# A change to a kernel

A Trainium2 kernel in raw Bass. Each change is traced through the code before it is run; then its result is given, and at the end why.

## The inputs

From the reference program:

~~~python
D_MODEL = 1024
BATCH = 1
SEQ = 256
DEPTH = 1
DEC_BATCH = 1
DEC_SEQ = 1024
PAST_LEN = 128
D_MIX = D_MODEL
POOL_WIDTH = D_MIX // 2
POOL_WINDOWS = (2, 4, 8, 16)
POOL_GROUP = POOL_WIDTH // len(POOL_WINDOWS)
MLSTM_WIDTH = D_MIX - POOL_WIDTH
MLSTM_HEADS = 4
MLSTM_HEAD_DIM = MLSTM_WIDTH // MLSTM_HEADS
CHUNK = 128
N_GATE_COLS = 4 * MLSTM_HEADS
OFF_POOL = 0
OFF_Q = OFF_POOL + POOL_WIDTH
OFF_K = OFF_Q + MLSTM_WIDTH
OFF_V = OFF_K + MLSTM_WIDTH
OFF_O = OFF_V + MLSTM_WIDTH
OFF_G = OFF_O + MLSTM_WIDTH
P_IN = OFF_G + N_GATE_COLS
N_GROUPS = 4
EXPERTS_PER_GROUP = 8
N_EXPERTS = N_GROUPS * EXPERTS_PER_GROUP
TOP_K_INNER = 2
D_EXPERT = D_MODEL // 2
MOE_BLOCK = 128
EPS = 1e-6
kernel_name = "hymba_pool_mlstm_hmoe_encoder"
_drawn_inputs = setup_inputs
def setup_inputs(seed: int = 0) -> dict:
    key = jax.random.key(seed)
    ks = jax.random.split(key, 20)
    f32 = jnp.float32
    nrm = lambda k, shape, s: jax.random.normal(k, shape, f32) * s
    H = MLSTM_HEADS
    i_bias = nrm(ks[6], (DEPTH, 2 * H), 0.1)
    f_bias = jnp.tile(jnp.linspace(3.0, 6.0, H, dtype=f32), 2)[None, :] + nrm(ks[7], (DEPTH, 2 * H), 0.1)
    return {
        "x_prompt": nrm(ks[0], (BATCH, SEQ, D_MODEL), 1.0),
        "x_sample": nrm(ks[1], (DEC_BATCH, DEC_SEQ, D_MODEL), 1.0),
        "norm1_g": 1.0 + nrm(ks[2], (DEPTH, D_MODEL), 0.05),
        "w_in": nrm(ks[3], (DEPTH, D_MODEL, P_IN), D_MODEL ** -0.5),
        "pool_w": nrm(ks[4], (DEPTH, len(POOL_WINDOWS), POOL_GROUP, POOL_GROUP), POOL_GROUP ** -0.5),
        "pool_scale": 1.0 + nrm(ks[5], (DEPTH, POOL_WIDTH), 0.1),
        "gate_b": jnp.concatenate([i_bias, f_bias], axis=-1),
        "head_norm_g": 1.0 + nrm(ks[8], (DEPTH, MLSTM_WIDTH), 0.05),
        "w_out": nrm(ks[9], (DEPTH, D_MIX, D_MODEL), D_MIX ** -0.5),
        "norm2_g": 1.0 + nrm(ks[10], (DEPTH, D_MODEL), 0.05),
        "router_group_w": nrm(ks[11], (DEPTH, D_MODEL, N_GROUPS), D_MODEL ** -0.5),
        "router_group_b": nrm(ks[12], (DEPTH, N_GROUPS), 0.01),
        "router_expert_w": nrm(ks[13], (DEPTH, D_MODEL, N_GROUPS, EXPERTS_PER_GROUP), D_MODEL ** -0.5),
        "router_expert_b": nrm(ks[14], (DEPTH, N_GROUPS, EXPERTS_PER_GROUP), 0.01),
        "expert_w_gate": nrm(ks[15], (DEPTH, N_EXPERTS, D_MODEL, D_EXPERT), D_MODEL ** -0.5),
        "expert_w_up": nrm(ks[16], (DEPTH, N_EXPERTS, D_MODEL, D_EXPERT), D_MODEL ** -0.5),
        "expert_w_down": nrm(ks[17], (DEPTH, N_EXPERTS, D_EXPERT, D_MODEL), D_EXPERT ** -0.5),
        "final_norm_g": 1.0 + nrm(ks[18], (D_MODEL,), 0.05),
    }
def setup_inputs(seed=0):
    import zlib
    import numpy as np
    out = dict(_drawn_inputs(seed))
    spreads = {}
    factors = {'router_group_b': 3.399, 'router_expert_b': 3.554}
    for name, (base, spread) in spreads.items():
        noise = np.random.default_rng([zlib.crc32(name.encode()), seed]).standard_normal(out[name].shape)
        drawn = base * np.exp(spread * noise) if base else spread * noise
        out[name] = __import__('jax').numpy.asarray(drawn.astype(out[name].dtype))
    for name, factor in factors.items():
        out[name] = (out[name] * factor).astype(out[name].dtype)
    return out
~~~

## The kernel

This version passes the check below. Parts that the changes do not touch are left out, as marked.

~~~python
from contextlib import ExitStack
import numpy as np
import concourse.bass as bass
from concourse import mybir
F32 = mybir.dt.float32
F32R = mybir.dt.float32r
BF16 = mybir.dt.bfloat16
I32 = mybir.dt.int32
ALU = mybir.AluOpType
ACT = mybir.ActivationFunctionType
AX = mybir.AxisListType
P = 128
KB = 1024
EPS = 1e-6
MASKED = -1e30
def build(nc, x_prompt, x_sample, norm1_g, w_in, pool_w, pool_scale, gate_b, head_norm_g, w_out,
          norm2_g, router_group_w, router_group_b, router_expert_w, router_expert_b,
          expert_w_gate, expert_w_up, expert_w_down, final_norm_g, y_prompt, y_sample):
    S0, D = x_prompt.shape[1:]
    S1 = x_sample.shape[1]
    T = S0 + S1
    NT = T // P
    C0 = S0 // P
    KD = D // P
    NG = pool_w.shape[1]
    WINDOWS = (2, 4, 8, 16)
    H = head_norm_g.shape[1] // P
    PW, MW = NG * P, H * P
    GR = router_group_w.shape[2]
    EPG = router_expert_w.shape[3]
    E = GR * EPG
    F = expert_w_gate.shape[3]
    KF = F // P
    NL = GR + E
    CAP = T
# ... lines 36 to 38 left out
    xn2_dram = nc.dram_tensor("xn2_scratch", (2 * T, D), F32).ap()
    w_dram = nc.dram_tensor("entry_weights", (2 * T, 1), F32).ap()
    y_dram = nc.dram_tensor("expert_rows", (2 * T, D), F32).ap()
    list_dram = nc.dram_tensor("row_lists", (CAP * E, 1), I32).ap()
    pooled_dram = nc.dram_tensor("pooledT", (PW, T), F32).ap()
    ogate_dram = nc.dram_tensor("ogateT", (MW, T), F32).ap()
    rows_dram = nc.dram_tensor("gate_rows", (NT, H // 2, 4, 2, P), F32).ap()
    units_dram = nc.dram_tensor("mlstm_units", (NT, H // 2, P, 5, 2, P), F32).ap()
    def tokens(t, a, b):
        return (a[0, t * P:(t + 1) * P, :] if t < C0 else b[0, (t - C0) * P:(t - C0 + 1) * P, :])
    base = (nc.sbuf_base + 63) // 64 * 64
    top = [base]
    def at(name, off, shape, dt):
        return nc.alloc_sbuf_tensor_at(name, shape, dt, offset=off)
    def const(name, shape, dt=F32):
        size = int(np.prod(shape[1:])) * (2 if dt == BF16 else 4)
        off = top[0]
        top[0] += (size + 31) // 32 * 32
        return at(name, off, shape, dt)
    ident = const("ident", [P, P])
    laterb = const("laterb", [P, P], BF16)
    onesb = const("onesb", [P, P], BF16)
# ... lines 61 to 67 stand in the diff
    hgain = const("hgain", [P, H])
    gbias = const("gbias", [64, 2])
    rw = const("rw", [P, KD, NL])
    rbias = const("rbias", [P, NL])
    g2_cols = const("g2_cols", [P, KD])
    ramp_i = const("ramp_i", [P, 2 * E], I32)
    ramp = const("ramp", [P, E])
    ebase = const("ebase", [P, E])
    rowval = const("rowval", [P, 2, NT], I32)
    epsc = const("epsc", [P, 1])
    onec = const("onec", [P, 1])
    cols = const("cols", [P, NT, 3, 8])
    decay = const("decay", [P, 8, NT])
    stat = const("stat", [P, 4, NT])
    hstat = const("hstat", [P, 2, NT, H])
    slot_i = const("slot_i", [P, NT, 2], I32)
    entry = const("entry", [P, NT, 2], I32)
    swapped = const("swapped", [P, NT])
    turn_sizes = const("turn_sizes", [P, 2])
    ROWS = top[0]
    inter_rows = const("inter_rows", [P, T])
    negm_rows = const("negm_rows", [P, T])
    mixf = at("mixf", ROWS, [P, 2, KD, P], F32)
    rt = at("rt", ROWS + 8 * KB, [P, 512], F32)
    sentinel = at("sentinel", ROWS, [80, E * CAP // 80], I32)
    slot_ramp_i = at("slot_ramp_i", ROWS + 8 * KB, [P, P + 1], I32)
    mprev = const("mprev", [64, NT])
    mlast = const("mlast", [64, NT])
    rgs = const("rgs", [P, NT, GR])
    rd21 = const("rd21", [P, NT])
    wts = const("wts", [P, 4, NT])
    chosen = const("chosen", [P, NT, E], BF16)
    half_steps = const("half_steps", [1, 4], I32)
    R0 = (top[0] + 63) // 64 * 64
    X0 = R0
    xT_hi = at("xT_hi", X0, [P, KD, T], F32R)
    xT_lo = at("xT_lo", X0 + 40 * KB, [P, KD, T], F32R)
# ... lines 105 to 109 left out
    qT = at("qT", Q0, [P, H, T], F32)
    kT = at("kT", Q0 + 20 * KB, [P, H, T], F32)
# ... lines 112 to 122 left out
    g_i, g_f, g_e, g_b, g_m = (at(n, A0 + 5 * KB * i, [64, T], F32)
# ... lines 124 to 136 left out
    WGT_F, QI_F, WGT_B, QI_B, KEY_B = range(5)
    stages = [[(at(f"stage{i}", off, [P, 5, 2, P], F32), 0, 5)] for i, off in enumerate((V0, ROWS, ROWS2, W_ST))]
    stages.append([(at("stage4a", V0 + 5 * KB, [P, 3, 2, P], F32), 0, 3), (at("stage4b", W_ST + 5 * KB, [P, 2, 2, P], F32), 3, 5)])
    def stage_part(st, j):
        tile, first, _ = next(x for x in stages[st] if x[1] <= j < x[2])
        return tile[:, j - first, :, :]
    N_FAR = 4
    first_units = at("first_units", X0 + 40 * KB, [P, KD, T], F32)
    units = [at(f"units{i}", Q0 + 6 * KB * i if i < 3 else V0, [P, H // 2, 6, P], F32) for i in range(4)]
    def unit_part(n, j):
        pair, idx = j % H // 2, 2 * (j // H) + j % 2
        if n < N_FAR:
            t = 2 * n + pair
            return first_units[:, idx, t * P:(t + 1) * P]
        return units[(n - N_FAR) % 4][:, pair, idx, :]
# ... lines 152 to 164 stand in the diff
    sq_c = at("sq_c", X0 + 36 * KB, [P, D], F32)
    assert c_off[0] <= END - 4 * NT * D
    m_off = [X0]
    def mbuf(name, shape, dt=F32):
        off = m_off[0]
        m_off[0] += (int(np.prod(shape[1:])) * 4 + 31) // 32 * 32
        return at(name, off, shape, dt)
    NST, NRG = 12, 6
    gx = mbuf("gx", [P, 2, D])
    yo = mbuf("yo", [P, 2, D])
    sg = mbuf("sg", [P, F])
    hh = mbuf("hh", [P, F])
    e_st = mbuf("e_st", [P, NST, 2, 512])
    e_hi = mbuf("e_hi", [P, NRG, 2, 512], F32R)
    e_lo = mbuf("e_lo", [P, NRG, 2, 512], F32R)
# ... lines 180 to 183 left out
    rows_to = mbuf("rows_to", [P, NT * E + 1], I32)
    row_of = mbuf("row_of", [P, 2], I32)
    row_to = mbuf("row_to", [P, 2], I32)
# ... lines 187 to 201 left out
    psum = nc.alloc_psum_tensor("psum", [P, 8, 512], F32)
# ... lines 203 to 205 left out
    with ctx:
# ... lines 207 to 245 left out
        chosen_done, route_done, rank_ready, slots_done, totals_ready, totals_read, wexp_done = (
            sem(n) for n in ("chosen_done", "route_done", "rank_ready", "slots_done", "totals_ready", "totals_read", "wexp_done"))
        e_load = [sem(f"e_load{i}") for i in range(NST)]
        first_rows, later_rows = sem("first_rows"), sem("later_rows")
# ... lines 250 to 262 left out
        dve_step, act_step = sem("dve_step"), sem("act_step")
# ... lines 264 to 288 left out
        def bank_free(eng, n):
# ... lines 290 to 292 left out
            if m < NPROJ and proj[m][0] == "g":
                eng.wait_ge(gates_took, proj[m][2] + 1)
            elif m < NPROJ and proj[m][0] == "o":
                eng.wait_ge(ev_full, place["o", proj[m][1] - O, proj[m][2]] + 1)
            elif m < NPROJ:
                eng.wait_ge(act_took, act_results(m + 1))
            else:
                eng.wait_ge(v_took, m - NPROJ + 1)
# ... lines 301 to 348 left out
            return 16 * len(stages[st]) * sum(stage_of(j) == st for j in range(upto))
        def wait(eng, s, value):
            if not isinstance(value, int) or value >= 1:
                eng.wait_ge(s, value)
        def slot_loads(i, b):
            return 8 * i + 16 - 8 * b
        def outs_before(i, b):
            return 8 * i - 8 * b
        def expert_at(i):
            return (i % GR) * EPG + (i // GR) % EPG
        def late_loads(t, last):
            own = 2 if late_slot(t) < NT - N_ADDED else 1
            return 16 * own if late_slot(t) % 2 else 16 * (last + 1 + own)
        def sums_taken(t):
            return NT - N_ADDED + sum(x not in ON_PE for x in range(t + 1))
# ... lines 364 to 370 stand in the diff
                return c, c, c % NRG, 1
            return 12 * i - 4 + c, (8 + c) % NST, (2 + c) % NRG, i + c // 4
        def down_piece(i, c):
            return 12 * i + 4 + c, 4 + c, (4 + c) % NRG, i + 1
        def last_piece(i, c):
            return 12 * i + 8 + c, 8 + c, (2 + c) % NRG, i + 1
        @block.sync
        def _(sp):
            def slice_in(m):
                if m >= 2:
                    sp.wait_ge(wlo_done, m - 1)
                if m == G:
                    sp.wait_ge(gate_zeros, 2)
                    for blk in range(4):
                        c = GATES + H * blk
# ... lines 386 to 393 left out
            sp.dma_start(g1_b[:, :], norm1_g[0:1, :].broadcast_to([P, D])).then_inc(norms_in, 16)
# ... lines 395 to 405 left out
            for dst, src in (
# ... lines 407 to 412 left out
                (rbias[:, 0:GR], router_group_b[0:1, :].broadcast_to([P, GR])),
                (rbias[:, GR:NL], router_expert_b[0:1].rearrange("a g e -> a (g e)").broadcast_to([P, E])),
            ):
                sp.dma_start(dst, src).then_inc(consts_in, 16)
            for m in range(G + 1, NSL - 2):
                slice_in(m)
                for kind, after, ready, rows in ((0, K + 1, rows_ready, negm_rows), (1, Q + 2, inter_done, inter_rows)):
                    if m == after:
                        sp.wait_ge(ready, 1)
                        for d in range(2):
                            for pair in range(H // 2):
                                r = 32 * d + 2 * pair
                                sp.dma_start(rows_dram[:, pair, 2 * d + kind, :, :].rearrange("c h n -> h c n"),
                                             rows[r:r + 2, :].rearrange("h (c n) -> h c n", n=P)).then_inc(rows_out, 16)
            def block_in(i):
# ... lines 428 to 435 left out
                wait(sp, blk_out[st], stage_signals(st, i))
                if st == 4:
                    sp.wait_ge(blk_out[0], stage_signals(0, N_EARLY))
                rows = rows_dram[ck, pair, :, :, :]
                for tile, first, stop in stages[st]:
                    n = min(stop, 4) - first
                    sp.dma_start(tile[:, 0:n, :, :].rearrange("p j h n -> p (j h n)"),
                                 rows[first:first + n, :, :].rearrange("j h n -> (j h n)").unsqueeze(0)
                                 .broadcast_to([P, n * 2 * P])).then_inc(blk_in[st], 16)
# ... lines 445 to 451 left out
            def unit_load(n):
                step, d, ck = unit(n)
                if n >= N_FAR + 4:
                    sp.wait_ge(num_ready, n - 3)
                    wait(sp, kv_ready, states_kept(n - 3))
# ... lines 457 to 526 left out
            sp.dma_start(g2_b[:, :], norm2_g[0:1, :].broadcast_to([P, D])).then_inc(norms_in, 16)
# ... lines 528 to 531 left out
            def pair_in(piece, src):
                number, slot, _, _ = piece
                wait(sp, elo_done, number + 2 - NST)
                sp.dma_start(e_st[:, slot:slot + 2, :, :].rearrange("p s a n -> p (s a n)"), src).then_inc(e_load[slot], 16)
            def gu_in(i, c):
                w = expert_w_up if c // 2 % 2 else expert_w_gate
                kk = 4 * (c // 4)
                pair_in(gu_piece(i, c), w[0, bass.ds(expert_at(i), 1), :, :]
                        .rearrange("a (p k) n -> p (a k) n", k=KD)[:, kk:kk + 4, :].rearrange("p k n -> p (k n)"))
            def down_in(piece, e, c):
                pair_in(piece, expert_w_down[0, bass.ds(expert_at(e), 1), :, :]
# ... lines 543 to 557 left out
            sp.dma_start(rows_to[:, 0:E], blocks[:, 0, :]).then_inc(first_rows, 16)
            for c in range(0, 4, 2):
                gu_in(1, c)
            sp.dma_start(rows_to[:, E:NT * E].rearrange("p (r e) -> p r e", e=E),
# ... lines 562 to 577 left out
            sp.dma_start(gf_b[:, :], final_norm_g.rearrange("(a d) -> a d", a=1).broadcast_to([P, D])).then_inc(norms_in, 16)
# ... lines 579 to 586 left out
            for t in LATE_ORDER:
# ... lines 588 to 590 left out
                sp.dma_start(spare(slot), y_dram[T + t * P:T + (t + 1) * P, :]).then_inc(e_load[slot], 16)
# ... lines 592 to 596 left out
        def _(pool):
# ... lines 598 to 625 left out
            pool.iota(rowval[:, :, :], pattern=[[T, 2], [P, NT]], base=0, channel_multiplier=1).then_inc(consts_done, 1)
            pool.iota(sentinel[:, :], pattern=[[0, E * CAP // 80 // P], [1, P]], base=2 * T,
# ... lines 628 to 637 left out
            pool.tensor_copy(slot_ramp[:, :], slot_ramp_i[:, 0:P]).then_inc(pool_step, 1)
            for i in range(NT):
                pool.tensor_copy(token_parts[:, i, 0:1], slot_ramp_i[:, P:P + 1])
                pool.memset(token_parts[:, i, 1:2], float(P * order[i] - 2 * T)).then_inc(pool_step, 1)
            for part, size in enumerate((float(T), -float(T))):
                pool.memset(turn_sizes[:, part:part + 1], size).then_inc(pool_step, 1)
            pool.wait_ge(pool_step, 21)
            pool.dma_start(list_dram.rearrange("(q n) a -> q (n a)", q=80), sentinel[:, :]).then_inc(table_set, 16)
            for i, (kind, c, s) in enumerate(ring):
                a, n = SEGS[s]
                dram = ogate_dram if kind == "o" else pooled_dram
                pool.wait_ge(ev_full, i + 1)
                pool.dma_start(dram[c * P:(c + 1) * P, a:a + n], ev[:, i % 4, 0:n]).then_inc(ev_out[i % 4], 16)
            pool.wait_ge(table_set, 16)
            for i in range(NB):
                pool.wait_ge(blk_in[stage_of(i)], stage_signals(stage_of(i), i + 1))
                for d, sign in enumerate((1, -1)):
                    logw = stage_part(stage_of(i), WGT_B if d else WGT_F)
                    ins = pool.affine_select(out=logw, in_=logw, compare_op=ALU.is_ge, fill=MASKED, base=0,
# ... lines 657 to 663 stand in the diff
                        in_=entry[:, order[i], k:k + 1], in_offset=None).then_inc(list_out[i % 2], 16)
            for i, t in enumerate(order):
                pool.wait_ge(xn2_done, i + 1)
                for copy in range(2):
                    pool.dma_start(xn2_dram[copy * T + t * P:copy * T + (t + 1) * P, :],
                                   xn2[:, i % 2, :]).then_inc(xn2_out[i % 2], 16)
                if i >= 1:
                    entries_out(i - 1)
            for i in range(2):
                pool.wait_ge(xn2_out[i], 32 * (NT // 2))
# ... lines 674 to 680 stand in the diff
                    pool.tensor_copy(row_of[:, b:b + 1], rows_to[:, bass.ds(i, 1)]).then_inc(row_picked, 1)
                    pool.wait_ge(row_picked, i - 4)
                    pool.sem_inc(pool_past, 1)
                    rows = row_of[:, b:b + 1]
                pool.indirect_dma_start(
                    out=gx[:, b, :], out_offset=None, in_=xn2_dram,
                    in_offset=bass.IndirectOffsetOnAxis(ap=rows, axis=0),
                    bounds_check=2 * T - 1, oob_is_err=False).then_inc(gx_load[b], 16)
            def rows_out(i, b):
                pool.wait_ge(y_left, i + 1)
                pool.wait_ge(y_right, i + 1)
                pool.tensor_copy(row_to[:, b:b + 1], rows_to[:, bass.ds(i, 1)]).then_inc(row_placed, 1)
                pool.wait_ge(row_placed, i + 1)
                pool.sem_inc(pool_past, 1)
                pool.indirect_dma_start(
                    out=y_dram, out_offset=bass.IndirectOffsetOnAxis(ap=row_to[:, b:b + 1], axis=0),
# ... lines 697 to 703 stand in the diff
                    out=w_row[:, b:b + 1], out_offset=None, in_=w_dram,
                    in_offset=bass.IndirectOffsetOnAxis(ap=rows, axis=0),
                    bounds_check=2 * T - 1, oob_is_err=False).then_inc(factor_in[b], 16)
            def add_rows(t):
                pool.dma_start(x1[:, t, :], y_dram[t * P:(t + 1) * P, :], accum_op=ALU.add).then_inc(rows_added[t], 16)
            pool.wait_ge(gx_zero, 1)
# ... lines 710 to 723 stand in the diff
            rows_in(3, 1)
            rows_out(0, 0)
            weights_in(2, 0)
            weights_in(3, 1)
            rows_in(4, 0)
            rows_out(1, 1)
            weights_in(4, 0)
            n_half = load_half_steps(pool)
            with pool.Fori(2, n_half) as j:
                rows_in(2 * j + 1, 1)
                rows_out(2 * j - 2, 0)
                weights_in(2 * j + 1, 1)
                rows_in(2 * j + 2, 0)
                rows_out(2 * j - 1, 1)
                weights_in(2 * j + 2, 0)
# ... lines 739 to 746 left out
            for b in range(2):
                pool.tensor_copy(row_to[:, b:b + 1],
                                 rows_to[:, bass.ds(2 * n_half - 2 + b, 1)]).then_inc(row_placed, 1)
            pool.wait_ge(row_placed, 2 * n_half)
            pool.sem_inc(pool_past, 1)
            for b in range(2):
# ... lines 753 to 756 left out
                pool.indirect_dma_start(
                    out=y_dram, out_offset=bass.IndirectOffsetOnAxis(ap=row_to[:, b:b + 1], axis=0),
                    in_=yo[:, b, :], in_offset=None, bounds_check=2 * T - 1, oob_is_err=False).then_inc(y_out[b], 16)
        @block.tensor
        def _(pe):
# ... lines 762 to 766 left out
            def one_row(row):
                return ident[0:64, row:row + 1].broadcast_to([64, P])
# ... lines 769 to 862 left out
            def unit_rows(n):
                step, d, ck = unit(n)
                pe.wait_ge(unit_in[unit_sem(n)], units_signalled(unit_sem(n), n + 1))
                if n >= 2:
                    pe.wait_ge(h_done, n - 1)
                    wait(pe, state_done, states_kept(n - 1))
# ... lines 869 to 907 left out
                                    (wo_hi[:, k, c], wo_lo[:, k, c]), k == 0, k == KD - 1)
                if half == 1 and stop == KD:
                    last.then_inc(out_ready, 1)
                if t == NT - 1 and half == 0 and stop == KD:
                    last.then_inc(out_ready, 1)
            def x1_transpose(t, k):
                return pe.transpose(psum[:, 5 + k // 4, (k % 4) * P:(k % 4 + 1) * P],
                                    x1[:, order[t], k * P:(k + 1) * P], ident[:, :])
            def x1_transposes(t):
                pe.wait_ge(x1_done, t + 1)
                if t >= 1:
                    pe.wait_ge(x1T_done, t)
                for k in range(KD):
                    last = x1_transpose(t, k)
                last.then_inc(x1T_ready, 1)
            def router(t):
# ... lines 924 to 930 stand in the diff
                    last = pe.matmul(psum[:, 7, 0:NL], x1T[:, k, :], rw[:, k, :], start=(k == 0), stop=(k == KD - 1))
                last.then_inc(logits_ready, 1)
            def last_router(first, stop):
                for k in range(first, stop):
                    last = pe.matmul(psum[:, LAST_ROUTED, 0:NL], x1T[:, k, :], rw[:, k, :], start=(k == 0),
                                     stop=(k == KD - 1))
                if stop == KD:
# ... lines 938 to 944 stand in the diff
                          stop=True).then_inc(rank_ready, 1)
            pe.wait_ge(wolo_done, KD - 1)
            pe.wait_ge(consts_done, N_CONST)
            def keep_busy(count):
                for n in range(count):
                    pe.matmul(psum[:, 4, :], mix_hi[0][:, n % KD, :], mix_hi[0][:, 0:4, :], start=True, stop=True)
            for t in range(NT - 1):
                if t == 0:
                    out_rows(t, 0, 0, KD - 1)
                    pe.wait_ge(wolo_done, KD)
                    out_rows(t, 0, KD - 1, KD)
                    pe.wait_ge(h_done, NU)
                    h_transposes(1)
                else:
                    out_rows(t, 0)
# ... lines 960 to 979 left out
            for k in range(4):
                last = x1_transpose(NT - 1, k)
            last.then_inc(x1T_ready, 1)
            out_rows(NT - 1, 1, 3, 6)
            pe.wait_ge(x1T_done, NT)
            last_router(0, 4)
            out_rows(NT - 1, 1, 6, KD)
            ranks(NT - 2)
            keep_busy(2)
            pe.wait_ge(x1_done, NT + 1)
            for k in range(4, KD):
                last = x1_transpose(NT - 1, k)
            last.then_inc(x1T_ready, 1)
            keep_busy(3)
            pe.wait_ge(x1T_done, NT + 1)
# ... lines 995 to 1005 stand in the diff
            keep_busy(8)
            pe.wait_ge(weights_step, 1)
            pe.transpose(psum[0:2 * NT, 7, 0:P], wts[:, 0:2, :].rearrange("p k t -> p (k t)"),
                         ident[:, :]).then_inc(weights_step, 1)
            keep_busy(12)
            def ex_transposes(i, b):
                pe.wait_ge(gx_load[b], slot_loads(i, b))
                wait(pe, exlo_done, 2 * i)
                for half in range(2):
                    for k in range(4 * half, 4 * half + 4):
                        last = pe.transpose(psum[:, 2 + half, (k % 4) * P:(k % 4 + 1) * P], gx[:, b, k:D:KD], ident[:, :])
                    last.then_inc(ext_ready, 1)
            def gate_up(i, b):
                wait(pe, h_ready, i)
                for c in range(8):
# ... lines 1021 to 1029 left out
            def down(piece, i, b, turned=None):
                pe.wait_ge(htlo_done, i + 1)
                wait(pe, y_left, i)
                wait(pe, y_right, i)
# ... lines 1034 to 1097 left out
        def _(act):
            steps = [0]
            def link(ins):
                steps[0] += 1
                ins.then_inc(act_step, 1)
                act.wait_ge(act_step, steps[0])
# ... lines 1104 to 1287 left out
            def hi_part(piece):
                number, slot, r, loads = piece
                act.wait_ge(e_load[slot - slot % 2], 16 * loads)
                wait(act, piece_used, number - NRG + 1)
# ... lines 1292 to 1297 left out
            for t in range(NT):
# ... lines 1299 to 1309 left out
                if t == NT - 2:
                    act.wait_ge(hT_ready, NT)
                    act.activation(gx[:, :, :], onec[:, 0:1].unsqueeze(2).broadcast_to([P, 2, D]), ACT.Copy,
# ... lines 1313 to 1344 left out
            def y_half(i, b, whole):
                act.wait_ge(piece_used, whole)
                wait(act, y_out[b], outs_before(i, b))
                act.activation(yo[:, b, 0:512], psum[:, 4, :], ACT.Copy).then_inc(y_left, 1)
            def silu(i):
                act.wait_ge(piece_used, gu_piece(i, 7)[0] + 1)
                wait(act, h_ready, i)
# ... lines 1352 to 1401 left out
        def _(dve):
            steps = [0]
            def link(ins):
                steps[0] += 1
                ins.then_inc(dve_step, 1)
                dve.wait_ge(dve_step, steps[0])
# ... lines 1408 to 1426 left out
            def x_norm(t):
# ... lines 1428 to 1431 left out
                dve.scalar_tensor_tensor(out=xn[:, t % 2, :], in0=x_in[:, t % 3, :], scalar=stat[:, 1, t:t + 1],
                                         in1=g1_b[:, :], op0=ALU.mult, op1=ALU.mult).then_inc(xn_done, 1)
# ... lines 1434 to 1451 left out
            def pool_group(g):
                w = WINDOWS[g]
                dve.wait_ge(act_took, act_results(last_use[g if g < NG - 1 else U_LAST]))
                wait(dve, pooled, g)
                src, bufs, r = u_ext[:, g, :], (ps_a, ps_b), 1
                link(dve.tensor_tensor(ps_a[:, 1:PADW], src[:, 0:PADW - 1], src[:, 1:PADW], ALU.add))
                lo, hi, cur = 1, PADW, 0
                while 2 * r < w:
                    lo, hi = lo + r, hi - r
                    link(dve.tensor_tensor(bufs[1 - cur][:, lo:hi], bufs[cur][:, lo - r:hi - r],
                                           bufs[cur][:, lo + r:hi + r], ALU.add))
                    cur, r = 1 - cur, 2 * r
                sums = bufs[cur]
                for seq, length in enumerate((S0, S1)):
                    for c, e in ((pos[seq], 0), (pos[seq] + length - 8, 8)):
                        ins = dve.tensor_tensor(sums[:, c:c + 8], sums[:, c:c + 8], edge[:, g, e:e + 8], ALU.mult)
                link(ins)
                for seq, length in enumerate((S0, S1)):
                    a = pos[seq]
                    ins = dve.scalar_tensor_tensor(out=u_ext[:, g, a:a + length], in0=sums[:, a:a + length],
                                                   scalar=1.0 / w, in1=u_ext[:, g, a:a + length],
                                                   op0=ALU.mult, op1=ALU.subtract)
                ins.then_inc(pooled, 1)
            def by_direction(fn):
                fn(slice(0, 32), slice(0, T), slice(0, T))
                ins = None
                for a, b in ((0, S0), (S0, T)):
# ... lines 1479 to 1487 left out
            def per_chunk(x):
                return x[:, :].unsqueeze(2).broadcast_to([64, NT, P])
            def chunked(x):
                return x[:, :].rearrange("p (c n) -> p c n", n=P)
            def gates_in(s, n):
# ... lines 1493 to 1496 left out
                dve.tensor_scalar(g_i[:, a:a + length], psum[0:64, n % 4, 0:length], gbias[:, 0:1], None, ALU.add)
                dve.tensor_scalar(g_f[:, a:a + length], psum[64:P, n % 4, 0:length], gbias[:, 1:2], None,
                                  ALU.add).then_inc(gates_took, 1)
            def gate_rows():
# ... lines 1501 to 1506 left out
                for c in range(NT):
                    ins = dve.tensor_tensor_scan(g_f[:, c * P:(c + 1) * P], g_b[:, c * P:(c + 1) * P],
                                                 zero_row[:, :], 0.0, ALU.add, ALU.add)
                link(ins)
            def gate_rows_stabilised():
# ... lines 1512 to 1517 left out
                for a, b in ((0, S0), (S0, T)):
                    ins = dve.tensor_tensor_scan(g_m[:, a:b], g_b[:, a:b], g_e[:, a:b], 0.0, ALU.add, ALU.max)
                link(ins)
                m_end = ends(g_m)
                for a, b in ((0, C0), (C0, NT)):
                    dve.tensor_tensor(mprev[:, a + 1:b], m_end[:, a:b - 1], b_end[:, a:b - 1], ALU.add)
                link(dve.tensor_copy(mlast[:, :], m_end))
                dve.wait_ge(table_set, 16)
                by_direction(lambda r, o, i: dve.tensor_scalar(negm_rows[r, o], g_m[r, i], -1.0, None, ALU.mult))
                dve.tensor_tensor(chunked(g_i), per_chunk(mprev), chunked(g_m), ALU.subtract)
                link(dve.scalar_tensor_tensor(out=g_b[:, :], in0=g_f[:, :], scalar=-1.0, in1=g_m[:, :],
                                              op0=ALU.mult, op1=ALU.subtract))
# ... lines 1530 to 1535 left out
            def block_products(i):
# ... lines 1537 to 1544 left out
                for d, dst in ((0, kT[:, heads, tok]), (1, stage_part(st, KEY_B))):
                    r = d * H + 2 * pair
                    dve.tensor_tensor(dst, keys, cols[:, ck, 2, r:r + 2].unsqueeze(2).broadcast_to([P, 2, P]), ALU.mult)
                for part in (QI_F, QI_B):
                    dve.tensor_tensor(stage_part(st, part), stage_part(st, part), qT[:, heads, tok], ALU.mult)
                dve.wait_ge(wgt_done, i + 1)
                for part in (WGT_F, WGT_B):
                    ins = dve.tensor_tensor(stage_part(st, part), scores, stage_part(st, part), ALU.mult)
                ins.then_inc(s_done, 1)
            for n, (kind, m, s) in enumerate(proj):
# ... lines 1555 to 1565 left out
                if kind == "g" and s == NS - 1:
                    dve.wait_ge(gates_took, 3)
                    dve.scalar_tensor_tensor(out=g_e[:, :], in0=g_f[:, :], scalar=-1.0, in1=g_f[:, :],
                                             op0=ALU.mult, op1=ALU.min).then_inc(g_abs, 1)
# ... lines 1570 to 1576 left out
            dve.tensor_tensor(rw[:, :, :], rw[:, :, :], g2_cols[:, :].unsqueeze(2).broadcast_to([P, KD, NL]),
                              ALU.mult).then_inc(rw_done, 1)
# ... lines 1579 to 1581 left out
            def heads_out(n):
# ... lines 1583 to 1588 left out
                wait(dve, h_done, n - 1)
                link(dve.tensor_tensor(den, num[:, :, :, P], low, ALU.max))
                link(dve.scalar_tensor_tensor(out=den, in0=num[:, :, :, P], scalar=-1.0, in1=den, op0=ALU.mult,
# ... lines 1592 to 1599 left out
                else:
                    for h in range(H):
                        old = state[:, d, h, :]
                        ins = dve.scalar_tensor_tensor(out=old, in0=old,
                                                       scalar=decay[:, d * H + h, step:step + 1],
                                                       in1=gained[:, h // 2, h % 2, :], op0=ALU.mult, op1=ALU.add)
                ins.then_inc(state_done, 1)
            def head_sum(i):
                t = order[i]
                dve.wait_ge(h_done, complete_after(t))
                dve.tensor_tensor(h_fb[:, 0, t, :], h_fb[:, 0, t, :], h_fb[:, 1, t, :], ALU.add).then_inc(hsum_done, 1)
# ... lines 1611 to 1613 left out
            def mix(i):
# ... lines 1615 to 1617 left out
                for k in range(H):
                    ins = dve.scalar_tensor_tensor(out=mixf[:, b, NG + k, :], in0=psum[:, 4 if i else 6, k * P:(k + 1) * P],
                                                   scalar=hgain[:, k:k + 1], in1=og[:, b, k, :],
                                                   op0=ALU.mult, op1=ALU.mult)
# ... lines 1622 to 1646 left out
            def residual(i):
# ... lines 1648 to 1651 left out
                dve.tensor_tensor(x1_t, x1_t, two(2 - 2 * b), ALU.add).then_inc(x1_done, 1)
            def second_norm(i):
# ... lines 1654 to 1660 left out
                dve.scalar_tensor_tensor(out=xn2[:, b, :], in0=x1[:, t, :], scalar=stat[:, 3, i:i + 1],
                                         in1=g2_b[:, :], op0=ALU.mult, op1=ALU.mult).then_inc(xn2_done, 1)
            lg, el = rt[:, 16:16 + GR], rt[:, 16 + GR:16 + NL]
            gtop, gr, etop, er, etop2, er2 = (rt[:, 52 + i:53 + i] for i in range(6))
            eq, barred = rt[:, 64:96], rt[:, 96:100]
            eopen, eopen2 = rt[:, 104:136], rt[:, 136:168]
            both, prod, rank = rt[:, 168:232], rt[:, 232:296], rt[:, 296:328]
            slot_f = rt[:, 328:330]
            def first_max(values, n, top, key):
                link(dve.tensor_reduce(top, values, AX.X, ALU.max))
                link(dve.scalar_tensor_tensor(out=eq[:, 0:n], in0=values, scalar=top, in1=ramp[:, E - n:E],
                                              op0=ALU.is_ge, op1=ALU.mult))
                link(dve.tensor_reduce(key, eq[:, 0:n], AX.X, ALU.max))
            def logits(t):
                dve.wait_ge(logits_ready, t + 1)
                wait(dve, chosen_done, t)
                src = psum[:, LAST_ROUTED if t == NT - 1 else 7, 0:NL]
                dve.scalar_tensor_tensor(out=rt[:, 16:16 + NL], in0=src, scalar=stat[:, 3, t:t + 1],
                                         in1=rbias[:, :], op0=ALU.mult, op1=ALU.add).then_inc(logits_taken, 1)
                dve.wait_ge(logits_taken, t + 1)
            def choose(t):
                first_max(lg, GR, gtop, gr)
                link(dve.tensor_scalar(barred, ramp[:, E - GR:E], gr, MASKED, ALU.not_equal, ALU.mult))
                link(dve.tensor_tensor(eopen.rearrange("p (g e) -> p g e", g=GR), el.rearrange("p (g e) -> p g e", g=GR),
                                       barred.unsqueeze(2).broadcast_to([P, GR, EPG]), ALU.add))
                first_max(eopen, E, etop, er)
                link(dve.tensor_scalar(both[:, 0:E], ramp[:, :], er, None, ALU.is_equal))
                link(dve.scalar_tensor_tensor(out=eopen2, in0=both[:, 0:E], scalar=MASKED, in1=eopen,
                                              op0=ALU.mult, op1=ALU.add))
                first_max(eopen2, E, etop2, er2)
                link(dve.tensor_scalar(both[:, E:2 * E], ramp[:, :], er2, None, ALU.is_equal))
                dve.tensor_tensor(chosen[:, t, :], both[:, 0:E], both[:, E:2 * E], ALU.add).then_inc(chosen_done, 1)
            def route_rest(t):
                swap = swapped[:, order[t]:order[t] + 1]
                link(dve.tensor_tensor(swap, er2, er, ALU.is_gt))
                dve.tensor_scalar(rgs[:, order[t], :], lg, gtop, None, ALU.subtract)
                dve.scalar_tensor_tensor(out=entry[:, order[t], :], in0=turn_sizes[:, :], scalar=swap,
                                         in1=rowval[:, :, order[t]], op0=ALU.mult, op1=ALU.add)
                dve.tensor_tensor(rd21[:, order[t]:order[t] + 1], etop2, etop, ALU.subtract).then_inc(route_done, 1)
            def route(t):
                logits(t)
                choose(t)
# ... lines 1703 to 1713 stand in the diff
                link(dve.tensor_tensor(prod.rearrange("p (k e) -> p k e", k=2), both.rearrange("p (k e) -> p k e", k=2),
                                       rank.unsqueeze(1).broadcast_to([P, 2, E]), ALU.mult))
                link(dve.tensor_reduce(slot_f, prod.rearrange("p (k e) -> p k e", k=2), AX.X, ALU.add))
                dve.tensor_copy(slot_i[:, t, :], slot_f).then_inc(slots_done, 1)
            def list_rows(t):
                list_rank(t)
                list_slots(t)
            def lo_part(piece):
                number, slot, r, _ = piece
                dve.wait_ge(ehi_done, number + 1)
                dve.tensor_tensor(e_lo[:, r, :, :], e_st[:, slot, :, :], e_hi[:, r, :, :].bitcast(F32),
                                  ALU.subtract).then_inc(elo_done, 1)
            dve.wait_ge(consts_done, N_CONST)
            for i in (2, 3):
                head_reciprocal(i, i, i + 1)
            def last_residual(half):
# ... lines 1730 to 1733 left out
                dve.tensor_tensor(x1[:, t, c], x1[:, t, c], psum[:, LAST_OUT + half, :],
                                  ALU.add).then_inc(x1_done, 1)
            def last_gain(half):
# ... lines 1737 to 1740 left out
                return dve.tensor_tensor(xn2[:, b, c], x1[:, t, c], g2_b[:, c], ALU.mult)
# ... lines 1742 to 1754 left out
                    last_gain(0)
                if t >= 1:
                    route(t - 1)
                if t + 4 < NT:
                    head_reciprocal(t + 4, t + 4, t + 5)
            i = NT - 1
            last_residual(1)
            last_gain(1)
            dve.wait_ge(x1T_ready, NT + 1)
            dve.tensor_copy(x1T[:, 4:KD, :], psum[:, 6, :].rearrange("p (k n) -> p k n", k=4)).then_inc(x1T_done, 1)
            dve.wait_ge(x1root_done, NT)
            dve.reciprocal(stat[:, 3, i:i + 1], stat[:, 3, i:i + 1]).then_inc(x1root_recip, 1)
            list_rows(NT - 2)
            dve.wait_ge(x1root_recip, 1)
            logits(i)
# ... lines 1770 to 1780 stand in the diff
            dve.tensor_scalar(half_steps[0:1, 0:1], half_steps[0:1, 2:3], 4, None,
                              ALU.logical_shift_left).then_inc(totals_read, 1)
            def ex_lo_part(i, b):
                for half in range(2):
                    k = slice(4 * half, 4 * half + 4)
                    dve.wait_ge(exhi_done, 2 * i + 1 + half)
                    dve.tensor_tensor(ex_lo[:, b, k, :], psum[:, 2 + half, :].rearrange("p (k n) -> p k n", k=4),
                                      ex_hi[:, b, k, :].bitcast(F32), ALU.subtract).then_inc(exlo_done, 1)
            def ht_lo_part(i, b):
                dve.wait_ge(hthi_done, i + 1)
                dve.tensor_tensor(ht_lo[:, b, :, :], psum[:, 6, :].rearrange("p (k n) -> p k n", k=KF),
                                  ht_hi[:, b, :, :].bitcast(F32), ALU.subtract).then_inc(htlo_done, 1)
            def y_half(i, b, whole):
                dve.wait_ge(piece_used, whole)
                wait(dve, y_out[b], outs_before(i, b))
                dve.tensor_copy(yo[:, b, 512:1024], psum[:, 5, :]).then_inc(y_right, 1)
            def hidden(i, b):
                dve.wait_ge(sg_done, i + 1)
                dve.wait_ge(factor_in[b], slot_loads(i, b))
                wait(dve, ht_ready, i)
                dve.scalar_tensor_tensor(out=hh[:, :], in0=psum[:, 1, :], scalar=w_row[:, b:b + 1], in1=sg[:, :],
                                         op0=ALU.mult, op1=ALU.mult).then_inc(h_ready, 1)
# ... lines 1803 to 1816 left out
            dve.tensor_scalar(wts[:, 1, :], rd21[:, :], 1.0, None, ALU.add)
            link(dve.tensor_reduce(wts[:, 0, :], rgs[:, :, :], AX.X, ALU.add))
            link(dve.tensor_tensor(wts[:, 2, :], wts[:, 0, :], wts[:, 1, :], ALU.mult))
            link(dve.reciprocal(wts[:, 0, :], wts[:, 2, :]))
            link(dve.tensor_tensor(wts[:, 1, :], wts[:, 0, :], rd21[:, :], ALU.mult))
            link(dve.tensor_tensor(wts[:, 2, :], wts[:, 1, :], wts[:, 0, :], ALU.subtract))
            link(dve.tensor_tensor(wts[:, 2, :], wts[:, 2, :], swapped[:, :], ALU.mult))
            link(dve.tensor_tensor(wts[:, 0, :], wts[:, 0, :], wts[:, 2, :], ALU.add))
# ... lines 1825 to 1832 left out
            dve.memset(rows_to[:, NT * E:NT * E + 1], 2 * T).then_inc(no_row, 1)
# ... lines 1834 to 1855 left out
            def early_sum(t):
                slot = early_slot(t)
                dve.wait_ge(e_load[slot], 16 if slot % 2 else 16 * (last_i + 2))
                dve.tensor_tensor(x1[:, t, :], x1[:, t, :], spare(slot), ALU.add).then_inc(f_sum, 1)
            def late_sum(t):
# ... lines 1861 to 1864 left out
                dve.tensor_tensor(x1[:, t, :], x1[:, t, :], spare(slot), ALU.add).then_inc(f_sum, 1)
            def final_norm(t):
# ... lines 1867 to 1871 left out
                dve.scalar_tensor_tensor(out=out, in0=pe_sum(t) if t in ON_PE else out, scalar=wts[:, 3, t:t + 1],
                                         in1=gf_b[:, :].rearrange("p (a n) -> p a n", a=2),
                                         op0=ALU.mult, op1=ALU.mult).then_inc(f_done, 1)
# ... lines 1875 to 1884 left out
def kernel(**inputs):
# ... lines 1886 to 1891 left out
    for name in _INS:
        a = _np.ascontiguousarray(inputs[name])
        arrays[f"in_{name}_dram"] = a
        args.append(nc.dram_tensor(f"in_{name}_dram", a.shape, _mybir.dt.from_np(a.dtype), kind="ExternalInput").ap())
    for i, name in enumerate(("x_prompt", "x_sample")):
        args.append(nc.dram_tensor(f"out_{i}_dram", inputs[name].shape, _mybir.dt.float32, kind="ExternalOutput").ap())
# ... lines 1898 to 1900 left out
~~~

## The check

Each version is built for the chip and then run in the instruction-level simulator with its race detector on. The run must end, and the outputs must be finite and agree with the reference within bounds. A version can fail by a data race, a semaphore race, a deadlock, NaN or inf, wrong values, a read of memory that it has not written, or a refusal by the build. The simulator fills memory that was never written with NaN and refuses most reads of bytes that still belong to an earlier tile.

## Change 1, to the kernel above

~~~diff
--- before.py
+++ after.py
@@ -61,7 +61,7 @@
     zero_row = const("zero_row", [64, P])
     slot_ramp = const("slot_ramp", [P, P], BF16)
     token_parts = const("token_parts", [P, NT, 2], BF16)
-    first_row = const("first_row", [P, 1], I32)
+    first_row = const("first_row", [P, 2], I32)
     edge = const("edge", [P, NG, 16])
     wpool = const("wpool", [P, NG, P])
     pscale = const("pscale", [P, NG])
@@ -152,13 +152,14 @@
     c_off = [Q0]
     def cbuf(name, shape, dt=F32):
         off = c_off[0]
-        c_off[0] += (int(np.prod(shape[1:])) * 4 + 31) // 32 * 32
+        c_off[0] += (int(np.prod(shape[1:])) * (2 if dt == BF16 else 4) + 31) // 32 * 32
         return at(name, off, shape, dt)
     mix_hi = [cbuf("mix_hi0", [P, KD, P], F32R), at("mix_hi1", W_ST, [P, KD, P], F32R)]
     mix_lo = [cbuf("mix_lo0", [P, KD, P], F32R), at("mix_lo1", W_ST + 4 * KB, [P, KD, P], F32R)]
     xn2 = cbuf("xn2", [P, 2, D])
     x1T = cbuf("x1T", [P, KD, P])
-    one_hot_rows = cbuf("one_hot_rows", [P, NT, P], BF16)
+    one_hots = cbuf("one_hots", [P, 2, NT, P], BF16)
+    one_hot_rows = [one_hots[:, e, :, :] for e in range(2)]
     x1 = at("x1", END - 4 * NT * D, [P, NT, D], F32)
     g2_b = at("g2_b", X0 + 72 * KB, [P, D], F32)
     og = at("og", X0 + 20 * KB, [P, 2, H, P], F32)
@@ -364,7 +365,7 @@
         def pe_sum(t):
             return two((0, 2, 6, 4)[ON_PE.index(t) % 4])
         def load_half_steps(eng):
-            eng.wait_ge(totals_read, 2)
+            eng.wait_ge(totals_read, 3)
             return eng.value_load(half_steps[0:1, 0:1], min_val=0, max_val=E // 2 * (NT - 1)) + E // 2
         def gu_piece(i, c):
             if isinstance(i, int) and i == 0:
@@ -657,7 +658,7 @@
                                              pattern=[[0, 2], [sign, P]], channel_multiplier=-sign)
                 ins.then_inc(masked, 1)
             def entries_out(i):
-                pool.wait_ge(slots_done, 2 * i + 2)
+                pool.wait_ge(slots_done, 3 * i + 3)
                 for k in range(2):
                     pool.indirect_dma_start(
                         out=list_dram, out_offset=bass.IndirectOffsetOnAxis(ap=slot_i[:, i, k:k + 1], axis=0),
@@ -674,7 +675,7 @@
             def rows_in(i, b):
                 wait(pool, ext_ready, 2 * i - 2)
                 if isinstance(i, int):
-                    rows = rows_to[:, i:i + 1] if i else first_row[:, :]
+                    rows = rows_to[:, i:i + 1] if i > 1 else first_row[:, i:i + 1]
                 else:
                     pool.wait_ge(factor_in[b], slot_loads(i - 2, b))
                     pool.sem_inc(pool_past, 1)
@@ -697,7 +698,7 @@
                     in_=yo[:, b, :], in_offset=None, bounds_check=2 * T - 1, oob_is_err=False).then_inc(y_out[b], 16)
             def weights_in(i, b):
                 if isinstance(i, int):
-                    rows = rows_to[:, i:i + 1] if i else first_row[:, :]
+                    rows = rows_to[:, i:i + 1] if i > 1 else first_row[:, i:i + 1]
                 else:
                     rows = row_of[:, b:b + 1]
                 pool.indirect_dma_start(
@@ -710,14 +711,15 @@
             pool.wait_ge(totals_read, 1)
             rows_in(0, 0)
             pool.sem_inc(pool_step, 1)
+            pool.wait_ge(totals_read, 2)
+            rows_in(1, 1)
             entries_out(NT - 1)
             pool.wait_ge(weights_step, 3)
             pool.dma_start(w_dram.rearrange("(q p) a -> q (p a)", p=P), w_rows[:, :]).then_inc(table_set, 16)
             pool.wait_ge(table_set, 32)
-            pool.wait_ge(first_rows, 16)
-            rows_in(1, 1)
             weights_in(0, 0)
             weights_in(1, 1)
+            pool.wait_ge(first_rows, 16)
             pool.wait_ge(no_row, 1)
             pool.wait_ge(later_rows, 16)
             rows_in(2, 0)
@@ -924,7 +926,7 @@
                 pe.wait_ge(x1T_done, t + 1)
                 if t >= 1:
                     pe.wait_ge(logits_taken, t)
-                    pe.wait_ge(slots_done, 2 * t)
+                    pe.wait_ge(slots_done, 3 * t)
                 else:
                     pe.wait_ge(rw_done, 1)
                 for k in range(KD):
@@ -938,7 +940,7 @@
                     last.then_inc(logits_ready, 1)
             def ranks(t):
                 pe.wait_ge(chosen_done, t + 1)
-                wait(pe, slots_done, 2 * t)
+                wait(pe, slots_done, 3 * t)
                 for t2 in range(t):
                     pe.matmul(psum[:, 7, 64:64 + E], onesb[:, :], chosen[:, t2, :], start=(t2 == 0), stop=False)
                 pe.matmul(psum[:, 7, 64:64 + E], laterb[:, :], chosen[:, t, :], start=(t == 0),
@@ -995,11 +997,12 @@
             last_router(4, KD)
             keep_busy(16)
             ranks(NT - 1)
-            pe.wait_ge(slots_done, 2 * NT - 1)
-            for t in range(NT):
-                last = pe.matmul(psum[:, 7, 200:202], one_hot_rows[:, t, :], token_parts[:, t, :], start=(t == 0),
-                                 stop=(t == NT - 1))
-            last.then_inc(totals_ready, 1)
+            for e in range(2):
+                pe.wait_ge(slots_done, 3 * NT - 2 + e)
+                for t in range(NT):
+                    last = pe.matmul(psum[:, 7, 200 + 2 * e:202 + 2 * e], one_hot_rows[e][:, t, :], token_parts[:, t, :],
+                                     start=(t == 0), stop=(t == NT - 1))
+                last.then_inc(totals_ready, 1)
             for t in range(NT):
                 last = pe.matmul(psum[:, 5, 0:E], onesb[:, :], chosen[:, t, :], start=(t == 0), stop=(t == NT - 1))
             last.then_inc(totals_ready, 1)
@@ -1703,11 +1706,16 @@
                 route_rest(t)
             def list_rank(t):
                 dve.wait_ge(rank_ready, t + 1)
-                wait(dve, slots_done, 2 * t)
+                wait(dve, slots_done, 3 * t)
                 link(dve.scalar_tensor_tensor(out=rank, in0=psum[:, 7, 64:64 + E], scalar=float(E), in1=ebase[:, :],
                                               op0=ALU.mult, op1=ALU.add))
-                dve.scalar_tensor_tensor(out=one_hot_rows[:, t, :], in0=slot_ramp[:, :], scalar=rank[:, 0:1],
+                dve.scalar_tensor_tensor(out=one_hot_rows[0][:, t, :], in0=slot_ramp[:, :], scalar=rank[:, 0:1],
                                          in1=chosen[:, t, 0:1].broadcast_to([P, P]), op0=ALU.is_equal,
+                                         op1=ALU.mult).then_inc(slots_done, 1)
+                second = expert_at(1)
+                link(dve.tensor_scalar(rt[:, 333:334], rank[:, second:second + 1], -1.0, None, ALU.add))
+                dve.scalar_tensor_tensor(out=one_hot_rows[1][:, t, :], in0=slot_ramp[:, :], scalar=rt[:, 333:334],
+                                         in1=chosen[:, t, second:second + 1].broadcast_to([P, P]), op0=ALU.is_equal,
                                          op1=ALU.mult).then_inc(slots_done, 1)
             def list_slots(t):
                 dve.wait_ge(route_done, t + 1)
@@ -1770,11 +1778,13 @@
             choose(i)
             route_rest(i)
             list_rank(i)
-            dve.wait_ge(totals_ready, 1)
-            link(dve.tensor_reduce(rt[:, 330:331], psum[:, 7, 200:202], AX.X, ALU.add))
-            dve.tensor_scalar(first_row[:, :], rt[:, 330:331], 2.0 * T, None, ALU.add).then_inc(totals_read, 1)
+            for e in range(2):
+                dve.wait_ge(totals_ready, e + 1)
+                link(dve.tensor_reduce(rt[:, 330 + 2 * e:331 + 2 * e], psum[:, 7, 200 + 2 * e:202 + 2 * e], AX.X, ALU.add))
+                dve.tensor_scalar(first_row[:, e:e + 1], rt[:, 330 + 2 * e:331 + 2 * e], 2.0 * T, None,
+                                  ALU.add).then_inc(totals_read, 1)
             list_slots(i)
-            dve.wait_ge(totals_ready, 2)
+            dve.wait_ge(totals_ready, 3)
             link(dve.tensor_reduce(rt[0:1, 331:332], psum[0:1, 5, 0:E], AX.X, ALU.max))
             link(dve.tensor_scalar(half_steps[0:1, 1:2], rt[0:1, 331:332], -1.0, None, ALU.add))
             link(dve.tensor_scalar(half_steps[0:1, 2:3], half_steps[0:1, 1:2], 7, None, ALU.logical_shift_right))
~~~

### Trace

**Step 1: the hunks in order.**
- `first_row` goes from `[P, 1]` to `[P, 2]`.
- `cbuf` sizes BF16 at 2 bytes. `one_hots` `[P, 2, NT, P]` BF16 replaces the single tile, with two views in `one_hot_rows`.
- `load_half_steps` waits for `totals_read` 3.
- `entries_out` waits for `slots_done` 3i+3.
- `rows_in` and `weights_in` take `first_row[:, i:i+1]` for i = 0 and 1.
- Pool moves `rows_in(1, 1)` ahead of `entries_out(NT - 1)`, behind `totals_read` 2. The `first_rows` wait moves below `weights_in(1, 1)`.
- PE changes the `slots_done` thresholds in `router` and `ranks`. It runs two one-hot groups into bank 7, columns 200:202 and 202:204, each with its own `totals_ready` increment.
- `list_rank` adds a second one-hot, through `rt[:, 333:334]`.
- DVE's tail reads bank 7 twice and writes both `first_row` columns. The later wait is `totals_ready` 3.

**Step 2: space.** T = 1280 and NT = 10. The old `one_hot_rows` was charged 10·128·4 = 5120 bytes. The new `one_hots` is charged 2·10·128·2 = 5120 bytes. The `cbuf` offsets after it do not move, as it is the only printed BF16 `cbuf`. `first_row` takes 8 bytes, rounded to 32, which is what 4 bytes rounded to. No address shifts.

**Step 3: `slots_done` counts.** Tile t now makes three increments: two in `list_rank` and one in `list_slots`. All are on DVE, with t in order.
- t = 0 gives 1, 2, 3. t = 5 gives 16, 17, 18. t = 9 gives 28, 29, 30.
- `entries_out(9)` waits for 30, which is tile 9 complete. `ranks(9)` waits for 27, which is tiles 0 to 8 complete.
- PE's `3 * NT - 2 + e` is 28 for e = 0 and 29 for e = 1. These are the two one-hots of tile 9.

The counts agree.

**Step 4: `totals_ready` and `totals_read`.** PE increments `totals_ready` to 1 and 2 after the two groups, and to 3 after the bank 5 group. DVE waits for 1, 2 and then 3. DVE raises `totals_read` to 1 and 2 in the loop, and to 3 at `half_steps[0:1, 0:1]`. Pool waits for 1, then 2, and the loaders wait for 3. PE's second group needs 29, which DVE issues before its first `totals_ready` wait, so no cycle forms here.

**Step 5: is the second one-hot the right one?** `expert_at(1)` = (1 % 4)·8 + 0 = 8. `rank[:, 8]` is the count times 32 plus `ebase[8]`. The change subtracts 1, so it needs `ebase[8]` = 1. The lines filling `ebase` are left out, but position 1 of each list block belongs to `expert_at(1)`, as `gu_in(1, c)` uses it.

The compared values are multiples of 32 up to 4064, exact in BF16. `token_parts` holds p and 128·order − 2560, also exact. A slot with no token sums to 0 and gives 2T = 2560, which `bounds_check=2 * T - 1` skips.

Could the entry be token + T instead? `entry` uses `swapped`, which is `er2 > er`. Both choices come from one group, because `barred` masks the others. Expert 8 is the first of group 1, just as expert 0 is the first of group 0. The argument that makes the bare token right for expert 0 therefore covers expert 8.

**Step 6: the new scratch.** `rt` has 512 columns. Column 333 is written under `link`, so its use as the pointer scalar follows its completion. The next trip's write follows `wait(dve, slots_done, 3 * t)`, after the earlier reader. Column 332 is written by the e = 1 reduce under `link` before `first_row[:, 1:2]` reads it. Column 331 stays with the maximum, and `slot_f` ends at 330. No printed use collides. The second one-hot's operands are SBUF fp32 and BF16, which VectorE takes.

**Step 7: the moved gather.** `rows_in(1, 1)` reads `first_row[:, 1:2]` after `totals_read` 2. The printed `gx_zero` wait precedes it, and the `xn2_out` waits come earlier in Pool's stream. `wait(pool, ext_ready, 0)` is skipped by `wait`. `weights_in(0)` and `weights_in(1)` no longer read `rows_to`. The first remaining user of `rows_to`, `rows_in(2, 0)`, comes after the moved `pool.wait_ge(first_rows, 16)`.

**Step 8: bank 7 around the two groups.** Does anything keep PE's second group away from DVE's read of the first? PE's stream for e = 0 is: wait 28, ten matmuls into `psum[:, 7, 200:202]`, `totals_ready` = 1. For e = 1 it is: `pe.wait_ge(slots_done, 3 * NT - 2 + e)`, which is 29, then ten matmuls into `psum[:, 7, 202:204]`.

DVE's stream is: one-hot 0 (28), the subtract, one-hot 1 (29), `dve.wait_ge(totals_ready, 1)`, then `tensor_reduce(..., psum[:, 7, 200:202], ...)`.

Value 29 precedes the reduce in DVE's stream, so PE's wait for 29 says nothing about that reduce. The reduce waits only for PE's first group. Before its second group, PE has no wait on `totals_read` or on any other mark of the reduce. Once the first group ends, the reduce is released, and PE's second group is also free once 29 stands. Both touch bank 7 on all 128 partitions, one reading and one writing.

**Step 9: do disjoint columns help?** The columns do not overlap, so the bytes are safe from overwriting. The second group's `start=True` clears written-bits over the bank but leaves data, and the first group is already finished, so its sums stand. But the Trainium skill's PSUM page says that a TensorE write and a VectorE read in one bank and quadrant at once raise `PSUM_COLLISION`, disjoint columns included, and that colliding reads mostly return wrong data. Its rule is to guard by bank and quadrant, not by address.

Before the change, the PE work after the first `totals_ready` went to bank 5, so the reduce had bank 7 to itself. The other printed bank 7 users hold to this: `router` waits on `logits_taken` and `slots_done`, and `ranks` on `chosen_done` and `slots_done`.

**Step 10: the remaining bank 7 accesses.** The e = 0 matmuls run beside the subtract and one-hot 1, which touch only SBUF. The e = 1 reduce runs beside the bank 5 group. The bank 5 reduce follows `totals_ready` 3. The `wts` transpose into bank 7 waits for `weights_step` 1, whose increment is in left-out lines. Only the pair in step 8 is open.

**Step 11: weighing.** Counts, indices, space and the moved gather hold. The one fault is PE's second one-hot group writing bank 7 while DVE's first reduce reads it, unordered on every schedule and released by nearly the same event. The forecast is a race reported as a PSUM bank conflict. The remaining doubt is whether the detector judges by bank or by bytes.

Verdict before the run: it fails with a data race (chance of passing: 13 in 100).

### Result

The version failed with a data race.

~~~text
PsumBankConflict: PSUM bank conflict (core 0): PE WRITE(psum) and the earlier DVE READ(psum) both use PSUM bank 7, partitions 0-31, and nothing orders them: the earlier instruction is DVE instruction #765 and engine PE is only synchronized with DVE instructions through #764.
Prior Instruction I-8009 : DVE TensorReduce wait:S[totals_ready]>=1 out=[dt.float32@rt_81_set+330:[[512, 128], [1, 1]]] in=[dt.float32@psum_set+3784:[[4096, 128], [1, 2]]] op=AluOpType.add axis=AxisListType.X  update:S[dve_step]++1
Current Instruction I-4450 :  PE Matmult wait:S[slots_done]>=29 out=[dt.float32@psum_set+3786:[[4096, 128], [1, 2]]] in=[dt.bfloat16@token_parts_54_set:[[20, 128], [1, 2]], dt.bfloat16@one_hots_135_set+1280:[[2560, 128], [1, 128]]] start_tensor_calc=True stop_tensor_calc=False tile_size=(128, 128) tile_position=(0, 0) 
~~~

## Trying a fix

Step 8 names this fault. The Matmult waiting for `slots_done` 29 opens the second group, and DVE #765, the `TensorReduce` released by `totals_ready` 1, reads the first. PE knows DVE only through #764, one-hot 1. The second group needs `totals_read` 1.

~~~diff
--- before.py
+++ after.py
@@ -1000,4 +1000,5 @@
             for e in range(2):
                 pe.wait_ge(slots_done, 3 * NT - 2 + e)
+                wait(pe, totals_read, e)
                 for t in range(NT):
                     last = pe.matmul(psum[:, 7, 200 + 2 * e:202 + 2 * e], one_hot_rows[e][:, t, :], token_parts[:, t, :],
~~~

`totals_read` 1 follows the linked reduce, so PE enters bank 7 only after that read. The helper skips e = 0. No cycle forms: DVE reaches `totals_read` 1 with PE's first group alone, and increment 2 needs the second group, so it follows PE's wait. Counts and space stay. A hidden fault could remain in left-out users of the wider `one_hots` bytes or in the earlier gather, but the printed order supports both. Chance of passing: 88 in 100.

The patched version passed the check.

The run confirms that waiting for `totals_read` 1 orders the second group behind the first reduce; the patched version was not run on a chip. The patch cures the fault. The mark stands on the `tensor_scalar` into `first_row`, one instruction later than the reduce, so the second group also gives up its overlap with that write. The early gather for row 1 is kept.

## Why change 1 failed

The deciding rule is the PSUM page's: two engines are kept apart by bank and quadrant, not by address, so disjoint columns of bank 7 need an order as much as shared ones do. Before the change the single one-hot group was followed by matmuls into bank 5, which left bank 7 to the reduce.

A chip would be harmed if the two overlap: the page gives `PSUM_COLLISION` and mostly wrong data for colliding reads, here a gather row index (not run).

The trace in hindsight. The forecast was right. Step 8 decided it, and step 9 rightly refused the disjoint columns as a defence.

One small slip in step 7: "`weights_in(0)` and `weights_in(1)` no longer read `rows_to`". The old `rows_to[:, i:i + 1] if i else first_row[:, :]` already kept index 0 off `rows_to`; only index 1 changed.

Step 5 rested on left-out fills of `ebase` and the slot ramp. Step 10 left the `wts` transpose's `weights_step` open. The result settles step 11's doubt: for two engines in PSUM the checker judges by bank and partitions, not by bytes. The patched version's pass supports steps 3 to 6, and the order of the gathers in step 7, for the simulator.

To carry over. When a change splits one PSUM result into two groups in the same bank, check that something orders the second group's matmuls and the other engine's read of the first, whichever comes first, or use another bank or other quadrants; disjoint columns do not protect them.
